# A change to a kernel

A Trainium2 kernel in raw Bass. Each change is traced through the code before it is run; then its result is given, and at the end why.

## The inputs

From the reference program:

~~~python
D_MODEL = 1024
BATCH = 1
SEQ = 256
DEPTH = 2
CHUNK = 64
Q_BLOCK = 128
PLE_DIM = 256
D_FF = 2816
CONV_DIM = 512
CONV_GROUPS = 8
CONV_K = 3
N_HEADS = 8
NOPE_DIM = 128
ROPE_DIM = 64
V_DIM = 128
Q_LORA = 384
KV_LORA = 256
ROPE_THETA = 10000.0
EPS = 1e-6
QK_DIM = NOPE_DIM + ROPE_DIM
ATTN_SCALE = QK_DIM ** -0.5
IN_SPLITS = (CONV_DIM, CONV_DIM, CONV_DIM, Q_LORA, KV_LORA, ROPE_DIM, D_MODEL, D_MODEL)
IN_COLS = sum(IN_SPLITS)
HEAD_DIM = 64
ATTN_WIDTH = D_MODEL // 2
ATTN_HEADS = ATTN_WIDTH // HEAD_DIM
KV_HEADS = 2
GROUP = ATTN_HEADS // KV_HEADS
IDX_HEADS = 16
IDX_DIM = 64
INDEX_TOPK = 256
CONV_WIDTH = D_MODEL // 4
CONV_KERNEL = 31
POOL_WIDTH = D_MODEL // 4
POOL_GROUPS = 4
POOL_GROUP_DIM = POOL_WIDTH // POOL_GROUPS
POOL_WINDOWS = (2, 4, 8, 16)
POOL_PAD = max(POOL_WINDOWS)
MIX_WIDTH = ATTN_WIDTH + CONV_WIDTH + POOL_WIDTH
D_FF_2 = 4 * D_MODEL
ROPE_THETA_2 = 500000.0
ROPE_DIM_2 = HEAD_DIM // 4
MAX_POS_OFFSET = 1024
NORM_EPS = 1e-6
LN_EPS = 1e-5
def setup_inputs(seed=0):
    out = dict(first_inputs(seed))
    for name, value in second_inputs(seed + 1).items():
        if name != "x":
            out[name + "_2"] = value
    return out
def setup_inputs(seed=0):
    import zlib
    import numpy as np
    out = dict(_drawn_inputs(seed))
    spreads = {}
    factors = {'q_norm': 3.255, 'kv_norm': 2.881, 'conv_ln_b_2': 4.396}
    for name, (base, spread) in spreads.items():
        noise = np.random.default_rng([zlib.crc32(name.encode()), seed]).standard_normal(out[name].shape)
        drawn = base * np.exp(spread * noise) if base else spread * noise
        out[name] = __import__('jax').numpy.asarray(drawn.astype(out[name].dtype))
    for name, factor in factors.items():
        out[name] = (out[name] * factor).astype(out[name].dtype)
    return out
~~~

## The kernel

This version passes the check below. Parts that the changes do not touch are left out, as marked.

~~~python
import math
from contextlib import ExitStack
import numpy as np
import concourse.bass as bass
from concourse import mybir
F32 = mybir.dt.float32
F32R = mybir.dt.float32r
I32 = mybir.dt.int32
ALU = mybir.AluOpType
ACT = mybir.ActivationFunctionType
AX_X = mybir.AxisListType.X
P = 128
T = 256
TB = T // P
D = 1024
KD = D // P
# ... lines 17 to 23 left out
RAWS = 3
RING = 4
LEAD = 3
CH = 2048
WORK = 4
X_SIZE, X_ROW, X_AT = 4124, 256, (28, 2076)
# ... lines 30 to 40 left out
IN_B, IN_C, IN_V, IN_Q, IN_GC, IN_GM = 0, 512, 1024, 1536, 2240, 3264
# ... lines 42 to 81 left out
def chunks_1():
# ... lines 83 to 85 left out
    conv_gate = [("w_in", 0, KD, IN_GC + i * 256, 256) for i in range(4)]
    out += conv_gate[:1]
    for hp in range(PAIRS):
# ... lines 89 to 111 left out
CHUNKS = {1: chunks_1(), 2: chunks_2()}
# ... lines 113 to 118 left out
def ring(here, c):
    return (CHUNK_AT[here] + c) % RING
def owner(here, c):
    at = CHUNK_AT[here] + c
    for block, layer in ALL:
        if CHUNK_AT[block, layer] <= at < CHUNK_AT[block, layer] + len(CHUNKS[block]):
            return (block, layer), at - CHUNK_AT[block, layer]
# ... lines 126 to 128 left out
F1, A1, B1, C1, E1 = 0, 33, 36, 42, 43
# ... lines 130 to 133 left out
G1 = F2 + 34
QK2, A2, G2_IN, KV2, P2, Q2, PW2, M2 = 0, 2, 3, 7, 8, 9, 14, 16
# ... lines 136 to 147 left out
    for hp in range(PAIRS):
# ... lines 149 to 175 left out
    def __init__(self, sem, one, two, tokens=0, before=0, between=0):
        self.sem, self.tokens = sem, tokens
# ... lines 178 to 183 left out
    def after(self, here, event):
        block, layer = here
        names = self.names.get(block)
        n = names.index(event) if names is not None and isinstance(event, (str, tuple)) else event
        value = self.tokens + self.base[block] + n + 1
        return layer * self.per[block] + value if block in (1, 2) else value
# ... lines 190 to 197 left out
class Taken:
# ... lines 199 to 202 left out
    def of(self, unit):
        return self.sems[unit % WORK]
# ... lines 205 to 209 left out
def build(nc, ins, out):
    with ExitStack() as ctx:
        def sb(name, shape, dt=F32):
            return ctx.enter_context(nc.sbuf_tensor(name, shape, dt))
        def semaphore(name):
            return ctx.enter_context(nc.semaphore(name))
        raw = sb("raw", [P, RAWS, CH])
        w_hi = sb("w_hi", [P, RING, CH], F32R)
        w_lo = sb("w_lo", [P, RING, CH], F32R)
# ... lines 219 to 250 left out
        xh, xl = (rows_at(x_rows, at, KD, X_ROW) for at in X_AT)
# ... lines 252 to 274 left out
        t1, t2 = kr1, kr2
# ... lines 276 to 280 left out
        preh, prel = ra[:, 6656:6912], ra[:, 6912:7168]
# ... lines 282 to 306 left out
        py = cut(fa, 5788, 2, T)
# ... lines 308 to 328 left out
        acc = ctx.enter_context(nc.psum_tensor("acc", [P, NB, 512], F32))
        work = ctx.enter_context(nc.psum_tensor("work", [P, WORK, 512], F32))
# ... lines 331 to 335 left out
        def bank(unit):
            return work[:, unit % WORK, :]
        def bank2(unit):
            return bank(unit).rearrange("p (a t) -> p a t", a=2)
        raw_full = [semaphore(f"raw_full{i}") for i in range(RAWS)]
        hi_done = Signal(semaphore("hi_done"), N1, N2)
        lo_done = Signal(semaphore("lo_done"), N1, N2)
        unit_ready = Signal(semaphore("unit_ready"), UNITS1, UNITS2, before=4)
        unit_taken = Taken([semaphore(f"unit_taken{i}") for i in range(WORK)], UNITS1, UNITS2, before=4)
# ... lines 345 to 369 left out
        for hp in range(PAIRS):
            part_1 += [("qn", hp), ("qr", hp), ("k", hp), ("v", hp)] + ([] if hp else ["y"])
# ... lines 372 to 377 left out
        part_hi = Signal(semaphore("part_hi"), part_1, part_2)
# ... lines 379 to 391 left out
        act_out = Signal(semaphore("act_out"),
                         [("gconv", 0)] + heads_of("exp")[:2] + [("gconv", 1)] + heads_of("exp")[2:]
                         + [("gconv", 2), "gmla", ("gconv", 3)]
                         + [("gate", i) for i in range(4)],
# ... lines 396 to 401 stand in the diff
        tap_added = Signal(semaphore("tap_added"), 0, LAST_TAP)
        diag_made = Signal(semaphore("diag_made"), 0, 1)
        pe_taps_done = Signal(semaphore("pe_taps_done"), 0, 1)
        pool_step = Signal(semaphore("pool_step"), 0, 9)
# ... lines 406 to 429 left out
        def release(here, c):
            block = here[0]
            if block == 1:
                for f, u, first in ((F1, U1["f1"], 0), (F2, U1["f2"], FF_STEPS - 1 + PAIRS - 1)):
                    if f <= c < f + 32 or (f, c) == (F1, F1 + 32) or (f, c) == (F2, F2 + 33):
# ... lines 435 to 438 left out
                        if c >= f + 32:
                            return acc_done, NB - 1 + (0 if f == F1 else 2 * NB)
# ... lines 441 to 484 left out
        def norm_rows(engine, name, layer, at, n, lead=False, slot=0):
            src = ins[name][layer]
            src = src.rearrange("(r c) -> r c", c=P) if not lead else src.rearrange("j (r c) -> (j r) c", c=P)
            engine.dma_start(vrow[at:at + n, slot % 2, :], src).then_inc(vrow_full[slot], 16)
# ... lines 489 to 500 left out
        def _(sp):
# ... lines 502 to 504 left out
            def load(block, layer, c):
                name, row, tiles, col, cols = CHUNKS[block][c]
                src = ins[name][layer, row:row + tiles * P, col:col + cols].rearrange("(k p) n -> p k n", p=P)
                at = CHUNK_AT[block, layer] + c
                dst = raw[:, at % RAWS, 0:tiles * cols].rearrange("p (k n) -> p k n", k=tiles)
                if at >= RAWS:
                    sp.wait_ge(lo_done.sem, at - RAWS + 1)
                    sp.sem_inc(slots_free, 1)
                sp.dma_start(dst, src).then_inc(raw_full[at % RAWS], 16)
# ... lines 514 to 572 left out
        def _(gp):
# ... lines 574 to 582 left out
            for layer in range(DEPTH):
# ... lines 584 to 609 left out
                for i, (dst, src) in enumerate(sums_of):
                    gp.wait_ge(pool_step.sem, pool_step.after(here, 2 * i))
                    by, rows = 2 ** i, slice(64 * (i % 2), 64 * (i % 2) + 64)
                    gp.tensor_tensor(dst[:, :, POOL_PAD:], src[:, :, POOL_PAD:],
                                     src[:, :, POOL_PAD - by:POOL_PAD + T - by], ALU.add).then_inc(pool_step.sem, 1)
# ... lines 615 to 618 left out
                gp.tensor_tensor(py, py, pu[:, :, POOL_PAD:], ALU.subtract).then_inc(pooled.sem, 1)
# ... lines 620 to 622 left out
        def _(act):
            def split_hi(here, c):
# ... lines 625 to 631 left out
                if permuted(here, c):
                    src = raw[:, r, 0:1152].rearrange("p (k h n) -> p k h n", k=3, h=2)
# ... lines 634 to 638 left out
                _, _, tiles, _, cols = chunk_shape(here, c)
                act.activation(w_hi[:, s, 0:tiles * cols], raw[:, r, 0:tiles * cols], ACT.Copy).then_inc(hi_done.sem, 1)
            def next_hi(here, c):
                if CHUNK_AT[here] + c + LEAD < N_ALL:
                    split_hi(here, c + LEAD)
            def norm_hi(here, n, gain, source, squares=True, banks=range(NB), dst=None, first=None):
                dst = xh if dst is None else dst
                for b in () if squares == "only" else banks:
                    s, e = source(b)
                    for k in (2 * b, 2 * b + 1):
# ... lines 649 to 652 left out
                        act.activation(dst[:, k, :], h[:, k, :], ACT.Copy,
                                       scale=1.0 if gain is None else column(here, gain + k)).then_inc(xh_ready.sem, 1)
# ... lines 655 to 677 left out
            def hi_of_unit(here, unit, name, dst, src):
                act.wait_ge(unit_ready.sem, unit_ready.after(here, unit))
                act.activation(dst, src, ACT.Copy).then_inc(part_hi.event(here, name), 1)
# ... lines 681 to 714 left out
            act.activation(w_hi[:, 0, 0:CH // 2], raw[:, 0, 0:CH // 2], ACT.Copy).then_inc(first_hi, 1)
            for layer in range(DEPTH):
                here = (1, layer)
                if layer == 0:
                    act.wait_ge(vec_ready.sem, 2)
                    norm_hi(here, 0, V1_FFN1, lambda b: (h_new, b - NB), squares=False, banks=(0,))
                    act.activation(w_hi[:, 0, CH // 2:], raw[:, 0, CH // 2:], ACT.Copy).then_inc(hi_done.sem, 1)
# ... lines 722 to 738 left out
                act.activation(krph, lat[:, 5, :], ACT.Copy).then_inc(part_hi.event(here, "krpre"), 1)
# ... lines 740 to 748 left out
                last.then_inc(part_hi.event(here, "lat"), 1)
                act.wait_ge(vec_out.sem, vec_out.after(here, "krsum"))
                act.activation(ka[0:64, 0, 0, :], kr1[0:64, :], ACT.Copy)
                act.activation(kb[64:128, 0, 0, :], kr1[0:64, :], ACT.Copy).then_inc(part_hi.event(here, "kr"), 1)
# ... lines 753 to 755 left out
                def conv_gate(i):
                    act.wait_ge(*unit_taken.at(here, UE["gc", i]))
                    act.activation(gcb[:, i % 2, :, :], gcb[:, i % 2, :, :], ACT.Sigmoid).then_inc(
                        act_out.event(here, ("gconv", i)), 1)
# ... lines 760 to 766 left out
                for hp in range(PAIRS):
                    hi_of_unit(here, UE["qn", hp], ("qn", hp), qnh, bank2(UE["qn", hp]))
                    hi_of_unit(here, UE["qr", hp], ("qr", hp), preh, bank(UE["qr", hp])[:, 0:T])
# ... lines 770 to 775 left out
                    else:
                        act.wait_ge(vec_out.sem, vec_out.after(here, "y"))
                        act.activation(yh, cg, ACT.Copy).then_inc(part_hi.event(here, "y"), 1)
                        next_hi(here, c)
                        conv_gate(0)
                    next_hi(here, c + 1)
                    act.wait_ge(vec_out.sem, vec_out.after(here, ("ropesum", hp)))
                    act.activation(qrh, t1, ACT.Copy).then_inc(part_hi.event(here, ("rope", hp)), 1)
# ... lines 784 to 793 left out
                                                  bias=small[:, 8 + 2 * hd + tb:9 + 2 * hd + tb],
                                                  accum_out=small[:, 16 + 2 * hd + tb:17 + 2 * hd + tb])
                        last.then_inc(act_out.event(here, ("exp", 2 * hp + hd)), 1)
                    if hp:
                        next_hi(here, c + 3)
# ... lines 799 to 806 stand in the diff
                output_hi(PAIRS - 1)
                conv_gate(2)
                next_hi(here, c)
                act.activation(smla, smla, ACT.Sigmoid).then_inc(act_out.event(here, "gmla"), 1)
                next_hi(here, c + 1)
                for b in range(NB):
                    if b == NB - 1:
                        conv_gate(3)
                    act.wait_ge(vec_out.sem, vec_out.after(here, ("merged", b)))
                    act.activation(mh[:, 2 * b:2 * b + 2, :], merged[:, 2 * b:2 * b + 2, :], ACT.Copy).then_inc(
                        part_hi.event(here, ("merged", b)), 1)
# ... lines 818 to 825 left out
                for i in range(4):
                    act.wait_ge(unit_ready.sem, unit_ready.after(here, U1["proj"] + i))
                    act.activation(pp[:, 2 * i:2 * i + 2, :], bank2(U1["proj"] + i), ACT.Copy).then_inc(
                        unit_taken.of(U1["proj"] + i), 1)
# ... lines 830 to 833 left out
                next_hi(here, G1)
                make_std(here, "ple")
                preload(ACT.Sigmoid)
                def next_layer(b):
                    if layer == 0:
                        norm_hi((1, 1), 0, V1_FFN1, lambda b: (h_new, b - NB), banks=(b,))
                    else:
                        act.wait_ge(h_new.sem, h_new.after(mid, b - NB))
                        for k in (2 * b, 2 * b + 1):
                            act.activation(xh[:, k, :], h[:, k, :], ACT.Copy, scale=joint[:, k:k + 1]).then_inc(xh_ready.sem, 1)
                        act.wait_ge(joint_ready, 1)
                        for k in (2 * b, 2 * b + 1):
                            last = act.activation(sq[:, k, :], h[:, k, :], ACT.Square, scale=joint[:, 8 + k:9 + k])
                        last.then_inc(sq_ready.sem, 1)
# ... lines 848 to 850 left out
                        act_out.event(here, ("gate", i)), 1)
                gate_sigmoid(0)
                gate_sigmoid(1)
                next_hi(here, G1 + 1)
# ... lines 855 to 865 stand in the diff
                make_scale_std(here, layer == 0)
                act.wait_ge(pw_full, layer * 64 + 64)
                act.activation(pwh[:, :, :], pw[:, :, :], ACT.Copy).then_inc(part_hi.event(here, "poolw"), 1)
                def rows_of(unit, rope, slot):
# ... lines 870 to 872 left out
                    last.then_inc(unit_taken.of(U2[unit]), 1)
# ... lines 874 to 903 left out
                for tb in range(TB):
# ... lines 905 to 907 left out
                    act.activation(tm[:, 0, tb, :], bank(unit)[:, 0:256], ACT.Copy, scale=rstd_col[:, tb:tb + 1]).then_inc(
                        unit_taken.of(unit), 1)
                next_hi(here, QK2 + 1)
                next_hi(here, A2)
# ... lines 912 to 918 left out
                act.activation(kb[64:128, 0, 2, :], bank(U2["kit"])[64:128, 0:T], ACT.Copy).then_inc(part_hi.event(here, "kit"), 1)
# ... lines 920 to 945 left out
                last.then_inc(part_hi.event(here, "v"), 1)
# ... lines 947 to 951 left out
                last.then_inc(part_hi.event(here, "kd"), 1)
# ... lines 953 to 963 left out
                act.activation(kb[64:128, 0, 0:2, :], bank2(U2["kt"])[64:128, :, :], ACT.Copy).then_inc(part_hi.event(here, "kt"), 1)
# ... lines 965 to 968 left out
                act.activation(pyh, py, ACT.Copy).then_inc(part_hi.event(here, "pooly"), 1)
# ... lines 970 to 977 left out
                def output(hd):
# ... lines 979 to 984 left out
                    last.then_inc(unit_taken.of(u), 1)
                exps(0)
                some_taps(1)
                for hd in range(HEADS):
# ... lines 989 to 994 left out
                    if hd == 0:
# ... lines 996 to 1000 left out
                        last.then_inc(part_hi.event(here, "pool"), 1)
# ... lines 1002 to 1028 left out
                act.activation(lyh, ln_s, ACT.Copy).then_inc(part_hi.event(here, "ly"), 1)
# ... lines 1030 to 1064 left out
                for i in range(4):
                    act.wait_ge(unit_ready.sem, unit_ready.after(here, U2["proj", i]))
                    act.activation(pp2[:, 2 * i:2 * i + 2, :], bank2(U2["proj", i]), ACT.Copy).then_inc(
                        unit_taken.of(U2["proj", i]), 1)
# ... lines 1069 to 1071 left out
                def next_layer(b):
                    if layer == 0:
                        norm_hi((2, 1), 0, V2_PRE, lambda b: (h_new, b - NB), banks=(b,))
# ... lines 1075 to 1081 left out
                next_layer(0)
                next_hi(here, G2 + 3)
                next_layer(1)
                gate_sigmoid(2)
                next_hi(here, G2 + 4)
                next_layer(2)
# ... lines 1088 to 1095 left out
                next_layer(3)
# ... lines 1097 to 1099 left out
        def _(v):
            made = [0]
            def chain(here, *instructions):
                instructions[-1].then_inc(step, 1)
                made[0] += 1
                v.wait_ge(step, made[0])
            def split_lo(here, c):
# ... lines 1107 to 1112 stand in the diff
                        view = [w[:, s, 0:1152].rearrange("p (k n) -> p k n", k=3)[:, :, lo:lo + 2 * n]
                                .rearrange("p k (h n) -> p k h n", h=2) for w in (w_hi, w_lo)]
                        last = v.tensor_tensor(view[1], src[:, :, :, a:a + n], view[0].bitcast(F32), ALU.subtract)
                    last.then_inc(lo_done.sem, 1)
                    return
                _, _, tiles, _, cols = chunk_shape(here, c)
                n = tiles * cols
                v.tensor_tensor(w_lo[:, s, 0:n], raw[:, r, 0:n], w_hi[:, s, 0:n].bitcast(F32), ALU.subtract).then_inc(lo_done.sem, 1)
# ... lines 1121 to 1123 left out
            def lo_part(here, name, dst, src, hi):
                v.wait_ge(part_hi.sem, part_hi.after(here, name))
                v.tensor_tensor(dst, src, hi.bitcast(F32), ALU.subtract).then_inc(part_lo.event(here, name), 1)
            def lo_of_unit(here, unit, name, dst, src, hi):
                v.wait_ge(part_hi.sem, part_hi.after(here, name))
                v.tensor_tensor(dst, src, hi.bitcast(F32), ALU.subtract).then_inc(unit_taken.of(unit), 1)
            def ready(here, unit):
                v.wait_ge(unit_ready.sem, unit_ready.after(here, unit))
# ... lines 1132 to 1136 left out
            def norm_lo(here, n, gain, banks=range(NB), x=None, rows=None):
                hi, lo = x or (xh, xl)
                for k in rows or range(2 * banks[0], 2 * banks[-1] + 2):
                    v.wait_ge(xh_ready.sem, xh_ready.after(here, n * KD + k))
                    if gain is None:
                        v.tensor_tensor(lo[:, k, :], h[:, k, :], hi[:, k, :].bitcast(F32), ALU.subtract).then_inc(xl_ready.sem, 1)
                    else:
                        v.scalar_tensor_tensor(lo[:, k, :], h[:, k, :], column(here, gain + k),
                                               hi[:, k, :].bitcast(F32), ALU.mult, ALU.subtract).then_inc(xl_ready.sem, 1)
# ... lines 1146 to 1154 left out
            def scaled(here, unit, dst):
                ready(here, unit)
                v.tensor_tensor(dst, bank2(unit), over(scale_row, 2), ALU.mult).then_inc(unit_taken.of(unit), 1)
            def ffn(here, f, u, name, use, following, x=None, third=None):
# ... lines 1159 to 1161 left out
                def gate_in(j):
                    scaled(here, u + 2 * j, gs[:, j % 2, :, :])
# ... lines 1164 to 1169 left out
                def hidden_lo(j):
                    p = j % 2
                    v.wait_ge(hh_ready.sem, hh_ready.after(here, e + j))
                    v.tensor_tensor(hl[:, p, :, :], hid[:, p, :, :], hh[:, p, :, :].bitcast(F32),
                                    ALU.subtract).then_inc(hl_ready.sem, 1)
# ... lines 1175 to 1216 left out
            for i in range(WORK):
                v.sem_inc(unit_taken.of(i), 1)
# ... lines 1219 to 1240 left out
            for b in range(NB):
                v.wait_ge(unit_ready.sem, unit_ready.after(start, b))
                v.tensor_copy(h[:, 2 * b:2 * b + 2, :], bank2(b)).then_inc(h_new.sem, 1)
                v.tensor_copy(small[:, b:b + 1], bank(b)[:, 0:1]).then_inc(unit_taken.of(b), 1)
            v.wait_ge(vec_ready.sem, 1)
            v.tensor_copy(vecs[:, 0, :], acc[:, 1, 0:P]).then_inc(vec_ready.sem, 1)
            cos1, sin1 = (cs[:, i, :] for i in range(2))
            for layer in range(DEPTH):
                here = (1, layer)
                if layer == 0:
                    v.wait_ge(vec_ready.sem, 2)
                    v.wait_ge(first_hi, 1)
                    v.tensor_tensor(w_lo[:, 0, 0:CH // 2], raw[:, 0, 0:CH // 2], w_hi[:, 0, 0:CH // 2].bitcast(F32),
                                    ALU.subtract).then_inc(first_lo, 1)
                    norm_lo(here, 0, V1_FFN1, banks=(0,))
                    v.wait_ge(hi_done.sem, 1)
                    v.tensor_tensor(w_lo[:, 0, CH // 2:], raw[:, 0, CH // 2:], w_hi[:, 0, CH // 2:].bitcast(F32),
                                    ALU.subtract).then_inc(lo_done.sem, 1)
# ... lines 1259 to 1290 left out
                v.wait_ge(part_hi.sem, part_hi.after(here, "lat"))
                for k in range(5):
                    last = v.scalar_tensor_tensor(latl[:, k, :], lat[:, k, :], column(here, V1_QN + k),
                                                  lath[:, k, :].bitcast(F32), ALU.mult, ALU.subtract)
                last.then_inc(part_lo.event(here, "lat"), 1)
                v.wait_ge(part_hi.sem, part_hi.after(here, "kr"))
                v.tensor_tensor(ka[0:64, 1, 0, :], kr1[0:64, :], ka[0:64, 0, 0, :].bitcast(F32), ALU.subtract)
                v.tensor_tensor(kb[64:128, 1, 0, :], kr1[0:64, :], ka[0:64, 0, 0, :].bitcast(F32), ALU.subtract).then_inc(
# ... lines 1299 to 1321 left out
                def conv_gate(i):
                    v.wait_ge(act_out.sem, act_out.after(here, ("gconv", i)))
                    chain(here, v.tensor_tensor(merged[:, 2 * i:2 * i + 2, :], merged[:, 2 * i:2 * i + 2, :],
                                                gcb[:, i % 2, :, :], ALU.mult))
                conv_gate_in(0)
                def conv_out(i):
                    u = UE["d", i]
                    ready(here, u)
                    if i == 0:
                        v.wait_ge(act_out.sem, act_out.after(here, ("gconv", 0)))
                        v.tensor_tensor(merged[:, 0:2, :], gcb[:, 0, :, :], bank2(u), ALU.mult).then_inc(unit_taken.of(u), 1)
                    else:
                        v.tensor_copy(merged[:, 2 * i:2 * i + 2, :], bank2(u)).then_inc(unit_taken.of(u), 1)
                c = E1
                def probs_lo(hp):
                    for hd in range(2):
                        u = UE[f"pt{hd}", hp]
                        lo_of_unit(here, u, (f"pt{hd}", hp), ptl[:, hd, :], bank(u)[:, 0:384], pth[:, hd, :])
                def output_lo(hp):
                    u = UE["o", hp]
                    lo_of_unit(here, u, ("o", hp), ol, bank2(u), oh)
                for hp in range(PAIRS):
# ... lines 1344 to 1352 stand in the diff
                        taken(here, U1["b"] + 6)
                        v.tensor_tensor(cg, cg, bg, ALU.mult).then_inc(vec_out.event(here, "y"), 1)
                    u = UE["rot", hp]
                    ready(here, u)
                    v.tensor_tensor(t2, bank(u)[:, 0:T], sin1, ALU.mult).then_inc(unit_taken.of(u), 1)
                    taken(here, u)
                    v.tensor_tensor(t1, t1, t2, ALU.add).then_inc(vec_out.event(here, ("ropesum", hp)), 1)
                    u = UE["v", hp]
                    lo_of_unit(here, u, ("v", hp), vl[:, hp % 2, :, :], bank2(u), vh[:, hp % 2, :, :])
                    if not hp:
                        lo_part(here, "y", yl, cg, yh)
                    next_lo(here, c)
                    if hp:
# ... lines 1366 to 1371 stand in the diff
                    else:
                        next_lo(here, c + 2)
                        for i in range(2):
                            conv_out(i)
# ... lines 1376 to 1383 left out
                        c += 4
                    else:
                        conv_gate_in(1)
                        next_lo(here, c + 6)
# ... lines 1388 to 1394 stand in the diff
                conv_gate_in(2)
                conv_gate(2)
                next_lo(here, c)
                def merged_lo(b):
# ... lines 1399 to 1401 left out
                for b in range(NB):
# ... lines 1403 to 1406 left out
                    if b == NB - 1:
                        conv_gate_in(3)
                        merged_lo(b - 1)
                        conv_gate(3)
# ... lines 1411 to 1419 left out
                for i in range(4):
                    ready(here, U1["w"] + i)
                    v.tensor_tensor(h[:, 2 * i:2 * i + 2, :], h[:, 2 * i:2 * i + 2, :], bank2(U1["w"] + i),
                                    ALU.add).then_inc(unit_taken.of(U1["w"] + i), 1)
# ... lines 1424 to 1430 left out
                ready(here, U1["vec"])
                if layer == 0:
# ... lines 1433 to 1436 left out
                    v.tensor_copy(vecs[:, 1, :], bank(U1["vec"])[:, 0:P]).then_inc(unit_taken.of(U1["vec"]), 1)
                else:
                    v.tensor_copy(vecs[:, 2:4, :], bank(U1["vec"])[:, 0:2 * P].rearrange("p (a b) -> p a b", a=2)).then_inc(
                        unit_taken.of(U1["vec"]), 1)
# ... lines 1441 to 1446 left out
                    chain(here, v.tensor_scalar(joint[:, 16:24], joint[:, 16:24], EPS, None, ALU.add))
                v.memset(small[:, 1:2], 0.0).then_inc(vec_ready.sem, 1)
                lo_of_unit(here, U1["p"], "p", pl[:, :, :], bank2(U1["p"]), ph[:, :, :])
                ffn(here, F2, U1["f2"], "ffn2", 2, (3, V1_PLE), x=(gh, gl))
# ... lines 1451 to 1459 stand in the diff
                    if layer == 0:
                        norm_lo((1, 1), 0, V1_FFN1, banks=(b,))
                        return
                    for k in (2 * b, 2 * b + 1):
                        v.wait_ge(xh_ready.sem, xh_ready.after((2, 0), k))
                        v.scalar_tensor_tensor(xl[:, k, :], h[:, k, :], joint[:, k:k + 1],
                                               xh[:, k, :].bitcast(F32), ALU.mult, ALU.subtract).then_inc(xl_ready.sem, 1)
                def gate_in(i):
# ... lines 1468 to 1484 stand in the diff
            for layer in range(DEPTH):
                here = (2, layer)
                def rope(view, heads, name):
                    n = (P, TB, heads, 16)
# ... lines 1489 to 1495 left out
                def rope_unit(unit, name, heads=4):
                    ready(here, U2[unit])
                    rope(bank2(U2[unit])[:, :, 0:heads * 64].rearrange("p a (b n) -> p a b n", b=heads), heads, name)
                def index_queries(c):
                    u = U2["qit", c]
                    lo_of_unit(here, u, ("qit", c), qil[:, c % 2, :, :], bank2(u), qih[:, c % 2, :, :])
# ... lines 1502 to 1508 left out
                def weighted(c):
                    for i in range(3):
                        v.wait_ge(*relu_done.at(here, 3 * c + i))
                        n, dst, tb = (T, idx[:, P:384], 1) if i < 2 else (P, idx[:, 0:P], 0)
                        for g in range(512 // n):
                            hd = INDEX_HEADS[c] + (2 * i if i < 2 else 0) + g
                            src = acc[:, 1 + i, g * n:g * n + n]
                            if c == 0 and g == 0 and i != 1:
                                last = v.tensor_scalar(dst, src, wi[:, tb, hd:hd + 1], None, ALU.mult)
                            else:
                                last = v.scalar_tensor_tensor(dst, src, wi[:, tb, hd:hd + 1], dst, ALU.mult, ALU.add)
                            chain(here, last)
                        v.sem_inc(dot_taken.sem, 1)
                def values_lo():
                    v.wait_ge(part_hi.sem, part_hi.after(here, "kd"))
                    for tb in range(TB):
                        last = v.scalar_tensor_tensor(vp[:, 1, tb, :, 64:128],
                                                      bank2(U2["kv"])[:, tb, P:2 * P].rearrange("p (g n) -> p g n", g=2),
                                                      rstd_col[:, tb:tb + 1], vp[:, 0, tb, :, 64:128].bitcast(F32),
                                                      ALU.mult, ALU.subtract)
                    last.then_inc(unit_taken.of(U2["kv"]), 1)
                next_lo(here, QK2)
                v.wait_ge(*col_ready.at(here, 0))
                chain(here, v.reciprocal(rstd_col, std_col))
                for tb in range(TB):
                    ready(here, U2["qk", tb])
# ... lines 1535 to 1546 left out
                v.wait_ge(part_hi.sem, part_hi.after(here, "poolw"))
                v.tensor_tensor(pwl[:, :, :], pw[:, :, :], pwh[:, :, :].bitcast(F32), ALU.subtract).then_inc(
# ... lines 1549 to 1552 left out
                v.wait_ge(part_hi.sem, part_hi.after(here, "kit"))
                kit = bank(U2["kit"])
                v.tensor_tensor(ka[0:64, 1, 2, :], kit[0:64, 0:T], ka[0:64, 0, 2, :].bitcast(F32), ALU.subtract)
                v.tensor_tensor(kb[64:128, 1, 2, :], kit[64:128, 0:T], kb[64:128, 0, 2, :].bitcast(F32), ALU.subtract).then_inc(
# ... lines 1557 to 1571 left out
                def keys_lo():
                    v.wait_ge(part_hi.sem, part_hi.after(here, "kt"))
                    kt = bank2(U2["kt"])
                    v.tensor_tensor(ka[0:64, 1, 0:2, :], kt[0:64, :, :], ka[0:64, 0, 0:2, :].bitcast(F32), ALU.subtract)
                    v.tensor_tensor(kb[64:128, 1, 0:2, :], kt[64:128, :, :], kb[64:128, 0, 0:2, :].bitcast(F32), ALU.subtract).then_inc(
# ... lines 1577 to 1580 left out
                src, dst = work_a, work_b
                for r in range(TOPK // 8):
# ... lines 1583 to 1600 left out
                    src, dst = dst, src
# ... lines 1602 to 1610 left out
                for hd in range(HEADS):
# ... lines 1612 to 1616 left out
                    if hd == 0:
                        v.wait_ge(part_hi.sem, part_hi.after(here, "pool"))
                        for k in range(2):
                            u = U2["poolw", k]
                            v.scalar_tensor_tensor(xl[:, 6 + k, :], bank(u)[:, 0:T], column(here, V2_PS + k),
                                                   xh[:, 6 + k, :].bitcast(F32), ALU.mult, ALU.subtract).then_inc(unit_taken.of(u), 1)
# ... lines 1623 to 1633 left out
                    if hd == 6:
# ... lines 1635 to 1638 left out
                        v.sem_inc(unit_taken.of(U2["mean"]), 1)
# ... lines 1640 to 1656 left out
                def post_norm(name, gain, following, x=None):
# ... lines 1658 to 1681 left out
                    if name == "mixpost":
                        v.sem_inc(unit_taken.of(U2["mix"]), 1)
# ... lines 1684 to 1690 left out
                for j in range(MLP_STEPS):
# ... lines 1692 to 1702 left out
                    v.tensor_tensor(hl[:, p, :, :], hid[:, p, :, :], hh[:, p, :, :].bitcast(F32), ALU.subtract).then_inc(
# ... lines 1704 to 1714 left out
                def next_layer(b):
                    if layer == 0:
                        norm_lo((2, 1), 0, V2_PRE, banks=(b,))
                def gated(i):
                    v.wait_ge(act_out.sem, act_out.after(here, ("gate", i)))
                    v.tensor_tensor(gate[:, i, :, :], gate[:, i, :, :], pp2[:, 2 * i:2 * i + 2, :], ALU.mult).then_inc(
                        unit_taken.of(U2["gate", i]), 1)
                    taken(here, U2["gate", i])
                    v.tensor_tensor(h[:, 2 * i:2 * i + 2, :], h[:, 2 * i:2 * i + 2, :], gate[:, i, :, :],
                                    ALU.add).then_inc(h_new.sem, 1)
# ... lines 1725 to 1734 left out
                for i in range(2, 4):
# ... lines 1736 to 1739 left out
                    gated(i)
                    next_layer(i)
# ... lines 1742 to 1753 left out
        def _(pe):
            def free(here, unit):
                pe.wait_ge(*unit_taken.at(here, unit - WORK))
            def weights(here, c):
                pe.wait_ge(lo_done.sem, lo_done.after(here, c))
                return w_hi[:, ring(here, c), :], w_lo[:, ring(here, c), :]
            def product(dst, pairs, start=True, stop=True, group=True):
                for i, ((ah, al), (bh, bl)) in enumerate(pairs):
                    pe.matmul(dst, ah, bh, start=start and i == 0, stop=False, skip_group_check=not group)
                    pe.matmul(dst, ah, bl, start=False, stop=False, skip_group_check=not group)
                    last = pe.matmul(dst, al, bh, start=False, stop=stop and i == len(pairs) - 1,
                                     skip_group_check=not group)
                return last
# ... lines 1767 to 1770 left out
            def tiles(pair, *index):
                return pair[0][index], pair[1][index]
            def columns(w, at, n=P):
                return w[0][:, at:at + n], w[1][:, at:at + n]
            everything = slice(None)
            def project(here, c, unit, depth=KD, cols=256, x=None, first=0, n=2):
                x = x or (xh, xl)
                free(here, unit)
                w = weights(here, c)
                for m in range(n):
                    last = product(bank2(unit)[:, m, :], [(columns(w, k * cols + (first + m) * P), tiles(x, everything, k, everything))
                                                          for k in range(depth)])
                last.then_inc(unit_ready.sem, 1)
# ... lines 1784 to 1793 stand in the diff
            def pair(here, c, units, wait, name=None, norm=None, n=(2, 2), x=None, idle=0):
                x = x or (xh, xl)
                for u in units:
                    free(here, u)
                w = [weights(here, c + i) for i in range(len(units))]
                warm(bank2(units[0])[:, 0, :], idle)
                for k in range(KD):
                    wait(k)
                    for i, u in enumerate(units):
                        for m in range(n[i]):
                            last = product(bank2(u)[:, m, :], [(columns(w[i], k * 256 + m * P), tiles(x, everything, k, everything))],
                                           start=k == 0 and m == 0, stop=k == KD - 1, group=False)
                        if k == KD - 1:
# ... lines 1807 to 1812 stand in the diff
                return wait
            def total(src, n, first=0):
                for k in range(n):
                    last = pe.matmul(sums[:, first, :], ones, src[:, k, :], start=k == 0, stop=k == n - 1)
                return last
            def summed_by_bank(here, event, dst, sem, src=sq):
                for b in range(NB):
                    pe.wait_ge(sq_ready.sem, sq_ready.after(here, event + b))
                    for k in (2 * b, 2 * b + 1):
                        last = pe.matmul(dst, ones, src[:, k, :], start=k == 0, stop=k == KD - 1)
                last.then_inc(sem, 1)
            def summed(here, name, norm, by_token=False):
                first = name == "scale"
                pe.wait_ge(folded.sem, folded.after(here, norm))
                last = total(sq, 1)
                if by_token:
                    for tb in range(TB):
                        last = pe.matmul(sums[:, 1, tb:tb + 1], sq[:, 0, tb * P:tb * P + P], ones[:, 0:1], start=True, stop=True)
                last.then_inc(sum_ready.sem if first else sum_ready.event(here, name), 1)
            def acc_free(here, name):
                pe.wait_ge(rstd_ready.sem, rstd_ready.after(here, name))
            def accumulate(here, c, x, done=None, first=False, banks=range(NB)):
                w = weights(here, c)
                for b in banks:
                    for a in range(2):
                        last = product(acc[:, b, a * T:a * T + T],
                                       [(columns(w, k * D + (2 * b + a) * P), tiles(x, everything, k, everything))
                                        for k in range(2)], start=first and a == 0, stop=done is not None, group=False)
                    if done is not None:
                        last.then_inc(acc_done.sem, 1)
                if done is None and NB - 1 in banks:
# ... lines 1844 to 1846 left out
            def ffn(here, f, u, n, name, use, before_last=None):
                last = f + (33 if before_last is not None else 32)
                e = 0 if use == 0 else FF_STEPS
                if (f, here) == (F1, (1, 0)):
                    free(here, u)
# ... lines 1852 to 1854 left out
                    w = w_hi[:, 0, :], w_lo[:, 0, :]
                    for k in range(KD):
                        if k == KD // 2:
                            weights(here, f)
                        normed(here, n)(k)
                        for m in range(2):
                            done = product(bank2(u)[:, m, :], [(columns(w, k * 256 + m * P), tiles((xh, xl), everything, k, everything))],
                                           start=k == 0 and m == 0, stop=k == KD - 1, group=False)
                    done.then_inc(unit_ready.sem, 1)
# ... lines 1864 to 1873 stand in the diff
                        acc_free(here, name)
                    pe.wait_ge(hl_ready.sem, hl_ready.after(here, e + j - 1))
                    accumulate(here, f + 3 * j + 1, hidden((j - 1) % 2), first=j == 1)
                if before_last is not None:
# ... lines 1878 to 1880 left out
            def flip(dst, src):
                return pe.transpose(dst, src, ident)
            start = (0, 0)
            pe.wait_ge(ident_full, 16)
            for b in range(NB):
                pe.wait_ge(x_full[b // 2], 16)
                free(start, b)
# ... lines 1888 to 1894 left out
            for layer in range(DEPTH):
                here = (1, layer)
                ffn(here, F1, U1["f1"], 0, "ffn1", 0)
                pair(here, A1, (U1["a"], U1["a"] + 1), normed(here, 1), "mix", 1)
# ... lines 1899 to 1902 left out
                free(here, unit)
                pe.wait_ge(part_lo.sem, part_lo.after(here, "krpre"))
                def rotated(dst, which, hi, lo):
                    pe.matmul(dst, rot_r[:, which, :], hi, start=True, stop=False)
                    return pe.matmul(dst, rot_r[:, which, :], lo, start=False, stop=True)
# ... lines 1908 to 1914 left out
                def probs(hp):
                    for hd in range(2):
                        u = UE[f"pt{hd}", hp]
                        free(here, u)
# ... lines 1919 to 1934 left out
                for hp in range(PAIRS):
# ... lines 1936 to 1947 left out
                    pe.wait_ge(*unit_taken.at(here, UE["qr", hp]))
                    rotated(bank(u)[:, 0:T], 0, preh, prel).then_inc(unit_ready.sem, 1)
# ... lines 1950 to 1994 left out
                halves(here, c, UE["gc", 2], lambda: output(PAIRS - 1))
# ... lines 1996 to 2003 left out
                free(here, U1["vec"])
# ... lines 2005 to 2014 left out
                free(here, U1["p"])
# ... lines 2016 to 2025 left out
                pair(here, G1, (U1["gate"], U1["gate"] + 1), normed(here, 3), "ple", 3, x=(gh, gl))
                for i in range(2, 4):
                    project(here, G1 + i, U1["gate"] + i, x=(gh, gl))
            for layer in range(DEPTH):
# ... lines 2030 to 2037 stand in the diff
                                                                       columns(w[k // 6], k % 6 * 336, 336))],
                                       start=k == 0, stop=k == KD - 1, group=False)
                        if k == KD - 1:
                            last.then_inc(unit_ready.sem, 1)
                halves(here, A2, U2["a"], lambda: summed(here, "pre" if layer else "scale", 0, by_token=True))
                def token_half(c, unit, tb, w):
                    return product(bank2(U2[unit])[:, tb, :], [(tiles((xh, xl), everything, k, slice(tb * P, tb * P + P)),
                                                                columns(w, k * 256, 256)) for k in range(KD)])
                def by_token(c, unit):
                    free(here, U2[unit])
                    w = weights(here, c)
# ... lines 2049 to 2051 left out
                def turned(unit, src, n=2):
                    free(here, U2[unit])
                    for t in range(n):
                        for tb in range(TB):
                            last = flip(bank2(U2[unit])[:, t, tb * P:tb * P + P], src[:, tb, t * P:t * P + P])
                    last.then_inc(unit_ready.sem, 1)
                def dots(c):
                    pe.wait_ge(*unit_taken.at(here, U2["qit", c]))
                    for i in range(3):
# ... lines 2061 to 2063 left out
                        for g in range(heads):
                            tile = i if i < 2 else g // 2
                            keys = (ka, kb)[g % 2]
                            last = product(acc[:, 1 + i, g * n:g * n + n],
# ... lines 2068 to 2087 left out
                pe.wait_ge(*part_hi.at(here, "kd"))
# ... lines 2089 to 2145 left out
                for hd in range(HEADS):
# ... lines 2147 to 2163 left out
                    if hd == 0:
                        pe.wait_ge(*part_lo.at(here, "poolw"))
                        pe.wait_ge(*part_lo.at(here, "pooly"))
                        for k in range(2):
                            u = U2["poolw", k]
                            free(here, u)
                            product(bank(u)[:, 0:T], [((pwh[:, k, :], pwl[:, k, :]), (pyh[:, k, :], pyl[:, k, :]))]).then_inc(
# ... lines 2171 to 2262 left out
            product(acc[:, 1, 0:T], [(columns(w, k * 256), rows[k]) for k in range(KD)]).then_inc(last_half, 1)
            third_quarter()
            free(here, U2["gate", 3])
            product(bank(U2["gate", 3])[:, 0:T], [(columns(w, k * 256 + P), rows[k]) for k in range(KD)]).then_inc(
# ... lines 2267 to 2306 left out
def kernel(**inputs):
# ... lines 2308 to 2313 left out
    for name in _INS + ["consts"]:
        a = arrays[f"in_{name}_dram"]
        ins[name] = nc.dram_tensor(f"in_{name}_dram", a.shape, mybir.dt.from_np(a.dtype), kind="ExternalInput").ap()
# ... lines 2317 to 2320 left out
~~~

## The check

Each version is built for the chip and then run in the instruction-level simulator with its race detector on. The run must end, and the outputs must be finite and agree with the reference within bounds. A version can fail by a data race, a semaphore race, a deadlock, NaN or inf, wrong values, a read of memory that it has not written, or a refusal by the build. The simulator fills memory that was never written with NaN and refuses most reads of bytes that still belong to an earlier tile.

## Change 1, to the kernel above

~~~diff
--- before.py
+++ after.py
@@ -396,6 +396,7 @@
                          ["gv"] + heads_of("exp") + ["lsilu"] + [("gate", i) for i in range(4)])
         vec_ready = Signal(semaphore("vec_ready"), 0, 0)
         joint_ready = semaphore("joint_ready")
+        half_lo = semaphore("half_lo")
         conv_done = Signal(semaphore("conv_done"), 0, 1)
         taps_made = Signal(semaphore("taps_made"), 0, len(SENT_TAPS))
         own_tap = Signal(semaphore("own_tap"), 0, len(OWN_TAPS))
@@ -799,8 +800,8 @@
                         c += 4
                     else:
                         next_hi(here, c + 5)
+                        next_hi(here, c + 6)
                         conv_gate(1)
-                        next_hi(here, c + 6)
                         next_hi(here, c + 7)
                         c = E2
                 probs_hi(PAIRS - 1)
@@ -855,11 +856,11 @@
                 next_layer(0)
                 next_hi(here, G1 + 2)
                 next_layer(1)
+                next_hi(here, G1 + 3)
                 gate_sigmoid(2)
                 gate_sigmoid(3)
                 next_layer(2)
                 next_layer(3)
-                next_hi(here, G1 + 3)
             for layer in range(DEPTH):
                 here = (2, layer)
                 next_hi(here, QK2)
@@ -1107,6 +1108,12 @@
                 at = CHUNK_AT[here] + c
                 v.wait_ge(hi_done.sem, at + 1)
                 s, r = at % RING, at % RAWS
+                if owner(here, c) == ((2, 0), A2):
+                    for m in range(2):
+                        hi, lo, src = (t.rearrange("p (k m n) -> p k m n", k=KD, m=2)[:, :, m, :]
+                                       for t in (w_hi[:, s, :], w_lo[:, s, :], raw[:, r, :]))
+                        v.tensor_tensor(lo, src, hi.bitcast(F32), ALU.subtract).then_inc(lo_done.sem if m else half_lo, 1)
+                    return
                 if permuted(here, c):
                     src = raw[:, r, 0:1152].rearrange("p (k h n) -> p k h n", k=3, h=2)
                     for a, n, lo in ((0, P, 0), (P, 64, 256)):
@@ -1344,9 +1351,9 @@
                     u = UE["qn", hp]
                     lo_of_unit(here, u, ("qn", hp), qnl, bank2(u), qnh)
                     u = UE["qr", hp]
-                    v.wait_ge(part_hi.sem, part_hi.after(here, ("qr", hp)))
-                    v.tensor_tensor(prel, bank(u)[:, 0:T], preh.bitcast(F32), ALU.subtract)
-                    v.tensor_tensor(t1, bank(u)[:, 0:T], cos1, ALU.mult).then_inc(unit_taken.of(u), 1)
+                    ready(here, u)
+                    v.tensor_tensor(t1, bank(u)[:, 0:T], cos1, ALU.mult)
+                    lo_of_unit(here, u, ("qr", hp), prel, bank(u)[:, 0:T], preh)
                     u = UE["k", hp]
                     lo_of_unit(here, u, ("k", hp), knl, bank2(u), knh)
                     if not hp:
@@ -1366,6 +1373,8 @@
                         probs_lo(hp - 1)
                     next_lo(here, c + 1)
                     lo_part(here, ("rope", hp), qrl, t1, qrh)
+                    if hp == 1:
+                        conv_gate(1)
                     scaled(here, UE["gm", hp], smla[:, 2 * hp:2 * hp + 2, :])
                     if hp:
                         output_lo(hp - 1)
@@ -1388,7 +1397,6 @@
                         for i in range(2, 4):
                             conv_out(i)
                         next_lo(here, c + 7)
-                        conv_gate(1)
                         c = E2
                 probs_lo(PAIRS - 1)
                 output_lo(PAIRS - 1)
@@ -1451,9 +1459,10 @@
                 next_lo(here, G1)
                 make_rstd(here, "ple")
                 taken(here, U1["proj"] + 3)
-                def gated(i):
+                def gate_product(i):
                     v.wait_ge(act_out.sem, act_out.after(here, ("gate", i)))
                     chain(here, v.tensor_tensor(gate[:, i, :, :], gate[:, i, :, :], pp[:, 2 * i:2 * i + 2, :], ALU.mult))
+                def gate_added(i):
                     v.tensor_tensor(h[:, 2 * i:2 * i + 2, :], h[:, 2 * i:2 * i + 2, :], gate[:, i, :, :],
                                     ALU.add).then_inc(h_new.sem, 1)
                 def next_layer(b):
@@ -1468,17 +1477,20 @@
                     scaled(here, U1["gate"] + i, gate[:, i, :, :])
                 gate_in(0)
                 gate_in(1)
-                gated(0)
-                gated(1)
+                for i in range(2):
+                    gate_product(i)
+                    gate_added(i)
                 next_lo(here, G1 + 1)
                 next_layer(0)
+                gate_in(2)
+                next_layer(1)
                 next_lo(here, G1 + 2)
-                next_layer(1)
-                gate_in(2)
                 gate_in(3)
-                gated(2)
-                gated(3)
+                gate_product(2)
+                gate_added(2)
+                gate_product(3)
                 next_layer(2)
+                gate_added(3)
                 next_layer(3)
                 next_lo(here, G1 + 3)
                 fold(mid if layer else (1, 1), 0)
@@ -1784,10 +1796,17 @@
             def halves(here, c, unit, between, x=None):
                 x = x or (xh, xl)
                 free(here, unit)
-                w = weights(here, c)
+                in_two = owner(here, c) == ((2, 0), A2)
+                if in_two:
+                    pe.wait_ge(half_lo, 1)
+                    w = w_hi[:, ring(here, c), :], w_lo[:, ring(here, c), :]
+                else:
+                    w = weights(here, c)
                 for m in range(2):
                     if m:
                         between()
+                        if in_two:
+                            weights(here, c)
                     last = product(bank2(unit)[:, m, :], [(columns(w, k * 256 + m * P), tiles(x, everything, k, everything))
                                                           for k in range(KD)])
                 last.then_inc(unit_ready.sem, 1)
@@ -1807,6 +1826,27 @@
                             last.then_inc(unit_ready.sem, 1)
                     if k == KD - 1 and name is not None:
                         summed(here, name, norm)
+            def pair_by_halves(here, c, units, wait, name, norm):
+                w = [None, None]
+                def rows_of_unit(i, ks):
+                    if w[i] is None:
+                        free(here, units[i])
+                        w[i] = weights(here, c + i)
+                    for k in ks:
+                        wait(k)
+                        for m in range(2):
+                            last = product(bank2(units[i])[:, m, :],
+                                           [(columns(w[i], k * 256 + m * P), tiles((xh, xl), everything, k, everything))],
+                                           start=k == 0 and m == 0, stop=k == KD - 1, group=False)
+                    return last
+                for i in range(2):
+                    rows_of_unit(i, range(KD // 2))
+                for k in range(KD // 2, KD):
+                    for i in range(2):
+                        last = rows_of_unit(i, (k,))
+                        if k == KD - 1:
+                            last.then_inc(unit_ready.sem, 1)
+                halves(here, c + 2, units[1] + 1, lambda: summed(here, name, norm))
             def normed(here, n):
                 def wait(k):
                     pe.wait_ge(xl_ready.sem, xl_ready.after(here, n * KD + k))
@@ -1864,10 +1904,12 @@
                     project(here, f + 1, u + 1)
                     halves(here, f + 2, u + 2, lambda: summed(here, name, n))
                     pe.wait_ge(start_sin, 1)
+                elif (f, here) == (F1, (1, 1)):
+                    pair_by_halves(here, f, (u, u + 1), normed(here, n), name, n)
                 else:
                     pair(here, f, (u, u + 1), normed(here, n), name, n)
                 for j in range(1, FF_STEPS):
-                    if j > 1 or (f, here) != (F1, (1, 0)):
+                    if j > 1 or f != F1:
                         project(here, f + 3 * j - 1, u + 2 * j)
                     project(here, f + 3 * j, u + 2 * j + 1)
                     if j == 1:
@@ -2030,8 +2072,10 @@
                 here = (2, layer)
                 for tb in range(TB):
                     free(here, U2["qk", tb])
-                w = [weights(here, c) for c in (QK2, QK2 + 1)]
+                w = [weights(here, QK2)]
                 for k in range(KD):
+                    if k == 6:
+                        w.append(weights(here, QK2 + 1))
                     pe.wait_ge(*xl_ready.at(here, k))
                     for tb in range(TB):
                         last = product(bank(U2["qk", tb])[:, 0:336], [(tiles((xh, xl), everything, k, slice(tb * P, tb * P + P)),
~~~

### Trace

1. The hunks in order.
- New semaphore `half_lo`.
- ACT, hp 0: `next_hi(here, c + 6)` moves ahead of `conv_gate(1)`; ring slot, `gcb[:, 1]`.
- ACT tail of block 1: `next_hi(here, G1 + 3)` moves ahead of `gate_sigmoid(2)`.
- DVE `split_lo`: chunk `((2, 0), A2)` is made in two halves; `w_lo`, `raw`, `half_lo`, `lo_done`.
- DVE, unit `qr`: the `t1` product comes first behind `ready`, then `prel`; `bank(u)`, `part_hi`, `unit_taken`.
- DVE `conv_gate(1)` moves from hp 0 to hp 1 (two hunks); `merged[:, 2:4]`, `gcb[:, 1]`, `act_out`.
- DVE `gated` is split into `gate_product` and `gate_added` and reordered; `gate`, `h`, `h_new`.
- PE `halves`: waits on `half_lo` for that one chunk.
- PE `pair_by_halves`, used for `(F1, (1, 1))`; the skip condition becomes `f != F1`.
- PE block 2: the wait for chunk `QK2 + 1` moves to `k == 6`.

2. ACT order at hp 0. `next_hi(here, c + 6)` splits chunk c + 9 into the slot of chunk c + 5, and its DMA waits for `lo_done` of chunk c + 6. Does either need ACT's `conv_gate(1)`? The event `("gconv", 1)` is awaited only by DVE's `conv_gate(1)`, which now sits in hp 1. In the `act_out` list it still falls between the second and third `exp`. There is no cycle and the count is unchanged.

3. ACT tail. `next_hi(here, G1 + 3)` splits chunk G1 + 6; LEAD 3 and RING 4 put it in the slot of G1 + 2. The load waits for `lo_done` of G1 + 3, which an earlier `next_lo(here, G1)` gives. PE's `project(here, G1 + 2, ...)` needs `free` of unit gate − 2 and `lo_done` of G1 + 2, and neither depends on `gate_sigmoid(2)`. The lines of `release` for these chunks are left out. On the printed lines ACT gets through.

4. The split chunk. A2 = 2. PE's last chunk in block 1 is G1 + 3, so G1 + 6 from layer 1 is chunk 2 of `(2, 0)`; from layer 0 it is chunk 2 of `(1, 1)`, which does not match. `half_lo` therefore rises once, to 1. The view is k = 8, m = 2, n = 128, which makes 2048 = CH. Half m covers columns `k*256 + m*128` onward, the ones `halves` reads as `k * 256 + m * P`. For m = 0 PE waits `half_lo >= 1`, which follows `v.wait_ge(hi_done.sem, at + 1)`, so `w_hi` is complete. DVE's m = 1 write meanwhile touches other bytes of SBUF. For m = 1 PE runs `weights(here, c)` first. `lo_done` still rises once for the chunk. All operands are SBUF on DVE, with the same types as the unsplit line. This hunk is consistent.

5. Unit `qr`, the readers of the bank. PE writes `bank(UE["qr", hp])` and increments `unit_ready`. ACT reads it in `hi_of_unit(here, UE["qr", hp], ("qr", hp), preh, bank(UE["qr", hp])[:, 0:T])`, whose only wait is `act.wait_ge(unit_ready.sem, unit_ready.after(here, unit))`. Before the change, both DVE reads stood behind `v.wait_ge(part_hi.sem, part_hi.after(here, ("qr", hp)))`, the completion of that ACT read. After it, `v.tensor_tensor(t1, bank(u)[:, 0:T], cos1, ALU.mult)` stands behind `ready(here, u)` alone, the same `unit_ready` value.

6. Does anything else order these two reads? Trip hp = 0: DVE's last wait on ACT is `("qn", 0)` in `lo_of_unit`, the ACT instruction before the `qr` copy. ACT has no wait on DVE between its `qn` and `qr` copies. The wait on `("qr", 0)` now comes after the `t1` product. Trips hp = 1 and the last pair run the same lines. Both engines read columns 0 to 255 of one bank on the same partitions, released by one increment. The Trainium skill, "PSUM — Partial Sum Buffer", states that two different engines on one bank and quadrant at once raise a collision error, a ScalarE read against a VectorE read included, and that colliding readers mostly get wrong data. This is an unordered bank conflict, first at layer 0, hp 0.

7. Rest of that hunk. Is `t1` safe? ACT's read `act.activation(qrh, t1, ACT.Copy)` of the previous pair is awaited by `lo_part(here, ("rope", hp), ...)`; at hp 0 `t1` is `kr1`, covered by the wait on `"kr"`. `unit_taken.of(u)` still rises once, now on the `prel` write that PE's `rotated` needs. The sum `t1 + t2` stands behind `taken(here, u)` of the later `rot` instruction. No second fault shows here.

8. DVE `conv_gate(1)` at hp 1. `merged[:, 2:4]` comes from `conv_out(1)` in hp 0. `gcb[:, 1]` is awaited through `("gconv", 1)`, and its next printed writer is `conv_gate_in(3)` after the loop. `chain` counts in trace order, so `made` stays in step. Whether `gcb` shares bytes with a buffer of hp 1 is in lines left out.

9. DVE tail. `gate_in(2)` waits for unit gate + 2, which step 3 shows PE can finish without later DVE work. `next_layer(1)` needs ACT's rows 2 and 3, which need `h_new` from `gate_added(1)`, already issued. `gate_product(3)` ends in `chain`, so `gate_added(3)` reads a finished `gate[:, 3]`. `next_layer(2)` reads rows 4 and 5 of `h` behind `xh_ready`, which ACT gives after `h_new` of `gate_added(2)`. `h_new` rises four times, in order 0 to 3.

10. `pair_by_halves`. Unit u takes k = 0..3, unit u + 1 takes k = 0..3, then k = 4..7 alternate. Each unit has its own bank; `start` is set only at k = 0, m = 0, so the m = 1 columns overwrite on cleared bits and then accumulate. `unit_ready` rises for u and u + 1 at k = 7, then for u + 2 in `halves`. At j = 1, `f != F1` is false, so `project(here, f + 2, u + 2)` is skipped in both layers and u + 2 is made once; F2 keeps it. Chunk f + 2 needs `next_lo(here, G1 + 3)`, and `summed` needs the `fold` right after it; neither waits on unit u + 2. Counts and order hold.

11. Block 2. `w[k // 6]` is `w[0]` for k = 0..5 and `w[1]` for k = 6 and 7; the append and its `lo_done` wait come before the k = 6 products. The banks remain guarded by `free`.

12. Weighing. The reorderings, `half_lo` and the new PE schedule close on printed waits. One fault remains: the `t1` product and ACT's `preh` copy read the same PSUM bank with no semaphore between them, on every pair of both layers, and it is met early in block 1. The forecast is a failure by PSUM bank conflict, reported as a data race; a pass would need the detector to let two readers share a bank.

Verdict before the run: it fails with a data race (chance of passing: 22 in 100).

### Result

The version failed with a data race.

~~~text
PsumBankConflict: PSUM bank conflict (core 0): Activation READ(work) and the earlier DVE READ(work) both use PSUM bank 6, partitions 0-31, and nothing orders them: the earlier instruction is DVE instruction #186 and engine Activation is only synchronized with DVE instructions through #180.
Prior Instruction I-4106 : DVE TensorTensor wait:S[unit_ready]>=39 out=[dt.float32@fa_set+7176:[[7704, 128], [1, 256]]] in=[dt.float32@work_set+1024:[[2048, 128], [1, 256]], dt.float32@cs_set:[[1024, 128], [1, 256]]] op=AluOpType.mult 
Current Instruction I-1586 : ACT Activation wait:S[unit_ready]>=39 out=[dt.float32r@ra_set+6660:[[10244, 128], [1, 256]]] in=[dt.float32@work_set+1024:[[2048, 128], [1, 256]], 0, 1, 0] func=ActivationFunctionType.Copy  update:S[part_hi]++1
  Fi
~~~

## Trying a fix

Steps 5 and 6 found it: DVE #186 is the `t1` product, the ACT instruction the `preh` copy. Both wait `unit_ready` >= 39 and read bank 6; ACT knows DVE only through #180. The product needs the `part_hi` wait that `ready(here, u)` replaced.

~~~diff
--- before.py
+++ after.py
@@ -1352,5 +1352,5 @@
                     lo_of_unit(here, u, ("qn", hp), qnl, bank2(u), qnh)
                     u = UE["qr", hp]
-                    ready(here, u)
+                    v.wait_ge(part_hi.sem, part_hi.after(here, ("qr", hp)))
                     v.tensor_tensor(t1, bank(u)[:, 0:T], cos1, ALU.mult)
                     lo_of_unit(here, u, ("qr", hp), prel, bank(u)[:, 0:T], preh)
~~~

ACT's completed `preh` copy now precedes both DVE reads of the bank. The product still comes before `prel`, whose single `unit_taken` increment releases the bank after both. The second wait for the same `part_hi` value in `lo_of_unit` is harmless, and no count changes. The ACT copy needs nothing from this DVE wait, so no cycle appears. The remaining risk is a fault in the later reordered parts, whose left-out lines the first run never reached. Chance of passing: 84 in 100.

The patched version passed the check.

The run confirms that the `part_hi` wait orders the two reads; the patched version was not run on a chip. The patch cures the fault. It gives up the early start of the `t1` product, hence its overlap with ACT's copy, but keeps the product ahead of `prel`. Making ACT's `preh` copy wait for an increment on the product would also order them.

## Why change 1 failed

The rule that decides the case is stated in the Trainium skill, "PSUM — Partial Sum Buffer": two different engines must not access one bank and quadrant at once, reads against reads included. In the passing kernel both DVE reads stood behind `v.wait_ge(part_hi.sem, part_hi.after(here, ("qr", hp)))`, which ACT's copy increments on completion. On a chip (not run) the skill page gives a collision error and mostly wrong data for readers that overlap, so the harm is real.

The trace in hindsight. Steps 5 and 6 decided it, and they hold. The result settles the doubt of step 12: the detector does not let two engines read one bank unordered. The message prints no `hp` or layer, so "first at layer 0, hp 0" is likely, not shown. Step 3 rested on the left-out `release` lines, step 8 on the left-out layout of `gcb`, step 9 on left-out ACT lines for the gate sigmoid. The patched version keeps those hunks and passes, so the check found no fault in them, in the simulator only. The trace named no second fault, and the run of the patched version showed none.

To carry over. When a PSUM read is moved ahead of a wait on another engine, list every other engine that reads or writes that bank in the same 32-partition quadrants, and check that a semaphore orders those accesses against the moved read. A shared wait on the producer orders neither reader against the other.
